# A change to a kernel

A Trainium2 kernel in raw Bass. Each change is traced through the code before it is run; then its result is given, and at the end why.

## The inputs

From the reference program:

~~~python
D_MODEL = 1024
BATCH = 1
SEQ = 1024
DEPTH = 1
DEC_BATCH = 8
DEC_SEQ = 4
PAST_LEN = 4096
PAGE_SIZE = 128
HEAD_DIM = 64
ATT_WIDTH = D_MODEL // 2
ATT_HEADS = ATT_WIDTH // HEAD_DIM
ATT_BRANCHES = ((128, 1), (512, 4), (2048, 16))
ATT_WINDOW = max(w for w, _ in ATT_BRANCHES)
ATT_SCALE = HEAD_DIM ** -0.5
HGRN_WIDTH = D_MODEL // 2
HGRN_DK = 128
HGRN_DV = 128
HGRN_HEADS = HGRN_WIDTH // HGRN_DK
HGRN_CHUNK = 64
MIX_WIDTH = ATT_WIDTH + HGRN_WIDTH
IN_SPLITS = (ATT_WIDTH, ATT_WIDTH, ATT_WIDTH, HGRN_WIDTH, HGRN_WIDTH, HGRN_WIDTH, HGRN_WIDTH)
IN_COLS = sum(IN_SPLITS)
N_KEYS = 128
N_EXPERTS = N_KEYS * N_KEYS
PEER_HEADS = 8
PEER_DKEY = 256
PEER_TOPK = 16
PEER_BLOCK = 128
EPS = 1e-6
kernel_name = "hybrid_dilated_attn_hgrn2_peer_step"
_drawn_inputs = setup_inputs
def setup_inputs(seed: int = 0) -> dict:
    key = jax.random.key(seed)
    ks = jax.random.split(key, 20)
    f32 = jnp.float32
    win_buf = min(ATT_WINDOW, PAST_LEN)
    nrm = lambda k, shape, s: jax.random.normal(k, shape, f32) * s
    return {
        "x_prompt": nrm(ks[0], (BATCH, SEQ, D_MODEL), 1.0),
        "x_sample": nrm(ks[1], (DEC_BATCH, DEC_SEQ, D_MODEL), 1.0),
        "cache_k_win": nrm(ks[2], (DEPTH, DEC_BATCH, win_buf, ATT_HEADS, HEAD_DIM), 1.0),
        "cache_v_win": nrm(ks[3], (DEPTH, DEC_BATCH, win_buf, ATT_HEADS, HEAD_DIM), 1.0),
        "state_hgrn": nrm(ks[4], (DEPTH, DEC_BATCH, HGRN_HEADS, HGRN_DK, HGRN_DV), 0.5),
        "norm1_w": 1.0 + nrm(ks[5], (DEPTH, D_MODEL), 0.02),
        "w_in": nrm(ks[6], (DEPTH, D_MODEL, IN_COLS), D_MODEL ** -0.5),
        "hgrn_norm_w": 1.0 + nrm(ks[7], (DEPTH, HGRN_DV), 0.02),
        "hgrn_lb_logits": nrm(ks[8], (DEPTH + 1, HGRN_WIDTH), 0.1),
        "w_out": nrm(ks[9], (DEPTH, MIX_WIDTH, D_MODEL), MIX_WIDTH ** -0.5),
        "norm2_w": 1.0 + nrm(ks[10], (DEPTH, D_MODEL), 0.02),
        "peer_wq": nrm(ks[11], (DEPTH, D_MODEL, PEER_HEADS * PEER_DKEY), D_MODEL ** -0.5),
        "peer_sub_keys": nrm(ks[12], (DEPTH, PEER_HEADS, 2, N_KEYS, PEER_DKEY // 2), (PEER_DKEY // 2) ** -0.5),
        "peer_u": nrm(ks[13], (DEPTH, N_EXPERTS, D_MODEL), D_MODEL ** -0.5),
        "peer_v": nrm(ks[14], (DEPTH, N_EXPERTS, D_MODEL), 0.5),
        "norm_f_w": 1.0 + nrm(ks[15], (D_MODEL,), 0.02),
    }
def setup_inputs(seed=0):
    import zlib
    import numpy as np
    out = dict(_drawn_inputs(seed))
    spreads = {}
    factors = {}
    for name, (base, spread) in spreads.items():
        noise = np.random.default_rng([zlib.crc32(name.encode()), seed]).standard_normal(out[name].shape)
        drawn = base * np.exp(spread * noise) if base else spread * noise
        out[name] = __import__('jax').numpy.asarray(drawn.astype(out[name].dtype))
    for name, factor in factors.items():
        out[name] = (out[name] * factor).astype(out[name].dtype)
    return out
~~~

## The kernel

This version passes the check below. Parts that the changes do not touch are left out, as marked.

~~~python
from contextlib import ExitStack
import concourse.bass as bass
from concourse import mybir
F32 = mybir.dt.float32
F16 = mybir.dt.float16
I32 = mybir.dt.int32
U32 = mybir.dt.uint32
ALU = mybir.AluOpType
ACT = mybir.ActivationFunctionType
AX = mybir.AxisListType
P = 128
D = 1024
DC = D // P
SEQ = 1024
SB, ST = 8, 4
NS = SB * ST
T = SEQ + NS
TT = SEQ // P
SL = 352
NSL = T // SL
H, DH = 8, 64
G, DK = 4, 128
NB = 2048
EPS = 1e-6
EXPERTS = 16384
PH, PK, TOPK = 8, 128, 16
# ... lines 27 to 30 left out
NCOL = NKEY + NS
CH = 32
NCH = SEQ // CH
FQ, FK, FHQ, FHF, FHG = range(5)
# ... lines 35 to 53 left out
W_SCALE = 16.0
# ... lines 55 to 67 left out
def shift_window(sp, x, n, windows_shifted):
    name, b, quarter = ("k", "v")[n % 2], n // 8, n // 2 % 4
# ... lines 70 to 73 left out
class Rows:
    def __init__(self, nc, c, m, x, half, name):
        sem = lambda n: c.enter_context(nc.semaphore(f"{name}_{n}"))
        self.half, self.table = half, x["experts"]
        self.slots, self.sums, self.row = m["row_slots"], m["row_sums"], m["x_row"]
        self.index, self.weight = m["row_index"], m["row_weight"]
        self.dots, self.acts, self.scaled = m["row_dots"], m["row_acts"], m["row_scaled"]
# ... lines 81 to 89 left out
    def dot(self, dve, k):
# ... lines 91 to 96 left out
        dve.tensor_tensor_reduce(self.slots[:, s, 0:D], self.slots[:, s, 0:D], self.row, 1.0, 0.0,
                                 ALU.mult, ALU.add, self.dots[:, s:s + 1]).then_inc(self.dot_ready, 1)
    def scale(self, act, k):
# ... lines 100 to 105 left out
        act.activation(self.scaled[:, s:s + 1], self.acts[:, s:s + 1], ACT.Copy,
                       scale=self.weight[:, self.half, k:k + 1]).then_inc(self.scale_ready, 1)
    def add(self, dve, k):
# ... lines 109 to 113 left out
        dve.scalar_tensor_tensor(out=total, in0=self.slots[:, s, D:2 * D], scalar=self.scaled[:, s:s + 1], in1=total,
                                 op0=ALU.mult, op1=ALU.add).then_inc(self.row_added, 1)
def flat(ap):
    return ap.rearrange("p a b -> p (a b)")
def build(nc, x):
    with ExitStack() as whole:
        arena = whole.enter_context(nc.sbuf_tensor("arena", [P, WORDS], F32))
        psum = whole.enter_context(nc.psum_tensor("psum", [P, 8, 512], F32))
        consts = whole.enter_context(nc.sbuf_tensor("consts", [P, 288], F32))
        def at(word, *shape):
            n = 1
            for s in shape:
                n *= s
            v = arena[:, word:word + n]
            if len(shape) == 2:
                v = v.rearrange("p (a b) -> p a b", a=shape[0])
            if len(shape) == 3:
                v = v.rearrange("p (a b c) -> p a b c", a=shape[0], b=shape[1])
            return v
# ... lines 133 to 159 left out
def project_in(nc, x, m, kv_out, windows_shifted, bias_loaded):
    psum, xn, feat, at = m["psum"], m["xn"], m["feat"], m["at"]
    parts = xn.bitcast(F16).rearrange("p c (k t) -> p c k t", k=2)
    with ExitStack() as c:
        sem = lambda n: nc.alloc_semaphore(name=n)
        word = W0
# ... lines 166 to 181 left out
        squared = sem("squared")
# ... lines 183 to 194 left out
        def _(sp):
# ... lines 196 to 205 left out
            sp.dma_start(m["bias"], x["bias_prompt"]).then_inc(bias_loaded, 16)
# ... lines 207 to 212 left out
        def _(pool):
            pool.memset(m["ones"], 1.0).then_inc(consts_ready, 1)
            pool.memset(m["ident"], 0.0).then_inc(consts_ready, 1)
# ... lines 216 to 219 left out
            pool.memset(m["eps"], EPS).then_inc(consts_ready, 1)
# ... lines 221 to 224 left out
        def _(act):
            for q in range(DC):
# ... lines 227 to 229 left out
                act.activation(sq[:, q % 2, :], xn[:, q, :], ACT.Square).then_inc(squared, 1)
# ... lines 231 to 235 left out
            for s in range(NSL):
                last = act.activation(rstd[:, s * SL:(s + 1) * SL], psum[:, s, 0:SL], ACT.Sqrt,
                                      bias=m["eps"], scale=1.0 / D)
# ... lines 239 to 250 left out
        def _(pe):
            pe.wait_ge(consts_ready, 6)
            for q in range(DC):
                pe.wait_ge(squared, q + 1)
# ... lines 255 to 293 left out
        def _(dve):
# ... lines 295 to 322 left out
            with dve.Fori(0, 5) as i:
                for p in range(2):
                    for j in range(2):
                        dve.wait_ge(group_ready, i * 4 + 2 * p + j + 1)
                        dve.sem_inc(settled["dve"], 1)
                        for s in range(NSL):
                            last = dve.tensor_scalar(
                                m["arena"][:, bass.ds(F0 + i * (4 * T) + (2 * p + j) * T + s * SL, SL)],
                                psum[:, 3 * j + s, 0:SL], kscale[:, bass.ds(i, 1)], None, ALU.mult)
# ... lines 332 to 334 left out
            for i in range(2):
                for p in range(2):
                    for t in range(9):
# ... lines 338 to 340 left out
                        dst = (m["v"], m["hi"])[i]
# ... lines 342 to 345 left out
def attend_prompt(nc, x, m, kv_out, windows_shifted, bias_loaded):
    psum, at = m["psum"], m["at"]
    with ExitStack() as c:
        sem = lambda n: nc.alloc_semaphore(name=n)
        word = W0
        bias = m["bias"]
        probs = at(word, 2, SEQ); word += 2 * SEQ
        turned = at(word, 2, SEQ); word += 2 * SEQ
# ... lines 354 to 359 left out
        inv = at(word, 2, 2); word += 4
# ... lines 361 to 369 left out
        out_copied = sem("out_copied")
# ... lines 371 to 376 left out
        before = [sum(pieces[:n]) for n in range(BLOCKS + 1)]
# ... lines 378 to 385 left out
        def _(pe):
            for turns in range(H // 2 // PAIRS):
                def scores(n):
                    pair, half, i = n // (2 * TT), n % 2, tile[n]
                    r = slice(64 * half, 64 * half + 64)
# ... lines 391 to 398 left out
                def turn(n):
                    i = tile[n]
                    pe.wait_ge(exp_ready, turns * BLOCKS + n + 1)
                    for b in range(pieces[n]):
                        pe.wait_ge(piece_copied, turns * PIECES + before[n] + b + SPARE - 1)
                        for k in range(4 * b, min(i + 1, 4 * b + 4)):
                            last = pe.transpose(psum[:, 4 + (before[n] + b) % 2, (k % 4) * P:(k % 4 + 1) * P],
                                                probs[:, n % 2, k * P:(k + 1) * P], m["ident"])
                        last.then_inc(piece_ready, 1)
                def values(n):
                    pair, half, i = n // (2 * TT), n % 2, tile[n]
                    pe.wait_ge(piece_copied, turns * PIECES + before[n + 1] + SPARE)
                    pe.wait_ge(out_copied, turns * TILES + n // 2 + 1)
                    for k in range(i + 1):
                        last = pe.matmul(psum[64 * half:64 * half + 64, 6 + n // 2 % 2, 0:P],
                                         at(V0 + k * 512 + turns * (PAIRS * P) + pair * P + 64 * half, 64),
# ... lines 415 to 417 left out
                    pe.matmul(psum[64 * half:64 * half + 64, 6 + n // 2 % 2, P:2 * P], m["ones"][:, 0:64],
# ... lines 419 to 428 left out
        def _(dve):
            dve.sem_inc(scores_read, 2)
            dve.wait_ge(bias_loaded, 16)
            for turns in range(H // 2 // PAIRS):
                def add_bias(n):
# ... lines 434 to 437 left out
                    dve.tensor_tensor_reduce(probs[:, n % 2, 0:width], scores[:, 0:width],
                                             bias[:, SEQ - width:SEQ], 1.0, LOWEST, ALU.add, ALU.max,
# ... lines 440 to 443 left out
                def share(n):
                    dve.wait_ge(exp_ready, turns * BLOCKS + n + 1)
                    dve.wait_ge(values_ready, turns * BLOCKS + n + 1)
                    dve.reciprocal(inv[:, n // 2 % 2, n % 2:n % 2 + 1], total[:, n // 2 % 2, n % 2:n % 2 + 1])
                    dve.drain()
                    dve.tensor_scalar(shares[:, n % 2, :], m["ident"], inv[:, n // 2 % 2, n % 2:n % 2 + 1], None,
                                      ALU.mult).then_inc(share_ready, 1)
                def scale_out(t):
# ... lines 452 to 455 left out
                    dve.tensor_tensor(at(XT0 + i * P + pair * T + turns * (PAIRS * T), P), psum[:, 6 + t % 2, 0:P],
                                      spread[:, t % 2, :], ALU.mult).then_inc(out_copied, 1)
# ... lines 458 to 466 left out
        def _(act):
            act.sem_inc(piece_copied, SPARE)
            act.sem_inc(out_copied, 2)
            act.sem_inc(values_ready, 2)
            for turns in range(H // 2 // PAIRS):
                def exps(n):
                    width = (tile[n] + 1) * P
                    act.wait_ge(max_ready, turns * BLOCKS + n + 1)
                    act.activation(probs[:, n % 2, 0:width], probs[:, n % 2, 0:width], ACT.Exp,
                                   bias=neg_top[:, n % 2, :],
# ... lines 477 to 490 left out
def hgrn(nc, x, m, windows_shifted):
    psum, at, feat, mix, hi = m["psum"], m["at"], m["feat"], m["mix"], m["hi"]
    GT = 4 * T
    with ExitStack() as c:
        sem = lambda n: nc.alloc_semaphore(name=n)
        q, b, gate = feat[:, FHQ, :, :], feat[:, FHF, :, :], feat[:, FHG, :, :]
        word = W0
        k = mix[:, 4:8, :]
        ek = at(word, G, T); word += GT
        causal = at(word, P); word += P
        causal_s = at(word, NS); word += NS
        only = at(word, SB); word += SB
        hnorm = at(word, 1); word += 1
        carry = at(word, G, NCH + 1); word += G * (NCH + 1)
        carry_s = at(word, 2, G * SB).rearrange("p a (g b) -> p a g b", g=G); word += 2 * G * SB
        state = at(word, 4, G, P); word += 4 * G * P
        sum_state = at(word, 2, G, P); word += 2 * G * P
# ... lines 508 to 515 stand in the diff
        k_tok = at(V0, 9, 512)
        hi_only = m["arena"][0:NS, W0:W0 + SB * 512].rearrange("p (b n) -> p b n", b=SB)
        loaded = sem("hgrn_loaded")
        step_act = sem("hgrn_act")
        step_dve = sem("hgrn_dve")
        keys_scaled = sem("hgrn_keys_scaled")
        turn_ready = sem("hgrn_turn_ready")
        turn_copied = sem("hgrn_turn_copied")
        pair_ready = sem("hgrn_pair_ready")
        masked_ready = sem("hgrn_masked_ready")
        masked_used = sem("hgrn_masked_used")
        update_ready = sem("hgrn_update_ready")
        update_read = sem("hgrn_update_read")
        state_ready = sem("hgrn_state_ready")
# ... lines 530 to 536 stand in the diff
        half_mixed = sem("half_mixed")
        part_added = sem("part_added")
        part_stored = [sem(f"part_stored{i}") for i in range(2)]
        block = c.enter_context(nc.Block())
        @block.sync
        def _(sp):
            for dst, name in ((causal, "causal"), (causal_s[0:NS], "causal_s"), (only[0:NS], "only"),
                              (hnorm, "hgrn_norm"), (state_s, "state")):
# ... lines 545 to 554 left out
            sp.wait_ge(step_dve, 1)
            sp.dma_start(w_half, x["w_out"][:, 0:4, :]).then_inc(w_half_loaded, 16)
            for t in range(9):
                rows = P if t < TT else NS
                sp.wait_ge(part_added, t + 1)
                sp.dma_start(x["h_part"][t * P:t * P + rows, :], part_tile[0:rows, t % 2, :]).then_inc(part_stored[t % 2], 16)
                if t + 2 < 9:
                    load_x(t + 2)
# ... lines 563 to 572 stand in the diff
            act.activation(ek, eq, ACT.Exp, scale=-1.0).then_inc(step_act, 1)
            act.drain()
            act.activation(eq, eq, ACT.Exp)
            act.activation(carry[:, :, 1:], carry[:, :, 1:], ACT.Exp)
            act.activation(carry_s, carry_s, ACT.Exp).then_inc(step_act, 1)
            for t in range(9):
# ... lines 579 to 584 stand in the diff
                if n >= 4:
                    act.wait_ge(out_ready, n - 3)
                for g in range(G):
# ... lines 588 to 595 stand in the diff
            for t in range(9):
                rows = P if t < TT else NS
                if t >= 2:
                    pe.wait_ge(turn_copied, t - 1)
                for g in range(G):
                    last = pe.transpose(psum[0:rows, t % 2, g * P:(g + 1) * P], k[:, g, t * P:t * P + rows],
                                        m["ident"])
                last.then_inc(turn_ready, 1)
            pe.wait_ge(turn_copied, 9)
# ... lines 605 to 616 stand in the diff
                    rows = slice(CH * j, CH * j + CH)
                    for g in range(G):
# ... lines 619 to 624 stand in the diff
                    if t == 0:
                        pe.wait_ge(w_half_loaded, 16)
                    else:
                        pe.wait_ge(part_added, t)
                for s in range(2):
                    last = pe.matmul(psum[0:rows, s, :], mix[:, q, t * P:t * P + rows], w_half[:, q, s * 512:(s + 1) * 512],
                                     start=q == 0, stop=q == 3)
                if q == 3:
                    last.then_inc(half_mixed, 1)
            pairs_and_updates(0)
            for t in range(TT):
                if t + 1 < TT:
                    pairs_and_updates(t + 1)
# ... lines 638 to 643 stand in the diff
                last.then_inc(masked_used, 1)
                for j in range(4):
                    n = 4 * t + j
                    pe.wait_ge(state_ready, n + 1)
                    for g in range(G):
                        last = pe.matmul(psum[:, 3, g * P + CH * j:g * P + CH * j + CH], state[:, n % 4, g, :],
                                         q[:, g, n * CH:n * CH + CH], start=False, stop=j == 3,
# ... lines 651 to 665 stand in the diff
                          masked[0:NS, g, 0:NS], start=g == 0, stop=False, skip_group_check=True)
            pe.wait_ge(step_dve, 3)
            for g in range(G):
                for s in range(SB):
                    last = pe.matmul(psum[:, 3, g * NS + ST * s:g * NS + ST * s + ST], state_s[:, g, s, :],
                                     q[:, g, SEQ + ST * s:SEQ + ST * s + ST], start=False, stop=s == SB - 1,
                                     skip_group_check=True)
            last.then_inc(out_ready, 1)
            for n in range(2 * G):
                g, half = divmod(n, 2)
                if n < 4:
                    pe.wait_ge(update_read, 4 * NCH)
                else:
                    pe.wait_ge(update_read, 4 * NCH + n - 3)
                last = pe.matmul(psum[:, 4 + n % 4, :].rearrange("p (b v) -> p b v", b=4),
# ... lines 681 to 702 stand in the diff
            mid, mid_s = CH // 2 - 1, ST // 2 - 1
            chunks = b[:, :, 0:SEQ].rearrange("p g (n c) -> p g n c", c=CH)
            chunks_s = b[:, :, SEQ:T].rearrange("p g (n c) -> p g n c", c=ST)
            for g in range(G):
                dve.tensor_tensor(eq[:, g, 0:SEQ].rearrange("p (n c) -> p n c", c=CH), chunks[:, g],
                                  chunks[:, g, :, mid:mid + 1].broadcast_to([P, NCH, CH]), ALU.subtract)
                dve.tensor_tensor(eq[:, g, SEQ:T].rearrange("p (n c) -> p n c", c=ST), chunks_s[:, g],
                                  chunks_s[:, g, :, mid_s:mid_s + 1].broadcast_to([P, SB, ST]), ALU.subtract)
            dve.drain()
            ends = eq[:, :, 0:SEQ].rearrange("p g (n c) -> p g n c", c=CH)[:, :, :, CH - 1]
            ends_s = eq[:, :, SEQ:T].rearrange("p g (n c) -> p g n c", c=ST)[:, :, :, ST - 1]
            dve.tensor_copy(carry[:, :, NCH], ends[:, :, NCH - 1])
            dve.memset(carry[:, :, 0], 1.0)
            dve.tensor_tensor(carry[:, :, 1:NCH], ends[:, :, 0:NCH - 1], chunks[:, :, 1:NCH, mid], ALU.add)
            dve.tensor_copy(carry_s[:, 0], chunks_s[:, :, :, mid_s])
            dve.tensor_copy(carry_s[:, 1], ends_s)
            dve.drain()
            dve.tensor_scalar(eq, eq, 40.0, -40.0, ALU.min, ALU.max)
            dve.drain().then_inc(step_dve, 1)
            dve.wait_ge(step_act, 1)
            dve.memset(sum_state[:, 0], 0.0)
            dve.tensor_tensor(k, k, ek, ALU.mult)
            dve.drain().then_inc(keys_scaled, 1)
            dve.wait_ge(step_act, 2)
# ... lines 727 to 735 stand in the diff
                dve.wait_ge(part_loaded[t % 2], 16 * (t // 2 + 1))
                if t >= 2:
                    dve.wait_ge(part_stored[t % 2], 16 * (t // 2))
                dve.tensor_tensor(part_tile[0:rows, t % 2, :], x_part[0:rows, t % 2, :],
                                  psum[0:rows, 0:2, :].rearrange("p a b -> p (a b)"), ALU.add).then_inc(part_added, 1)
            for t in range(TT):
                dve.wait_ge(pair_ready, t + 1)
                if t >= 1:
                    dve.wait_ge(masked_used, t)
                dve.tensor_tensor(masked, psum[:, 2, :].rearrange("p (g t) -> p g t", g=G),
                                  causal.unsqueeze(1).broadcast_to([P, G, P]), ALU.mult).then_inc(masked_ready, 1)
                for j in range(4):
                    n = 4 * t + j
                    dve.wait_ge(update_ready, n + 1)
                    if n >= 1:
                        dve.wait_ge(update_read, G * n)
                        dve.wait_ge(state_ready, n)
                    for g in range(G):
                        dve.scalar_tensor_tensor(out=sum_state[:, (n + 1) % 2, g, :], in0=sum_state[:, n % 2, g, :],
# ... lines 755 to 807 stand in the diff
    ROUND = 4
    with ExitStack() as c:
        sem = lambda n: c.enter_context(nc.semaphore(n))
        word = W0
        q_apart = at(word, 4 * SB, NS).rearrange("p (c b) r -> p c b r", c=4); word += 4 * SB * NS
        k_new = at(word, 4, NS); word += 4 * NS
        bias = at(word, 2, NCOL); word += 2 * NCOL
# ... lines 815 to 817 left out
        top = at(word, 2, 1); neg_top = at(word + 2, 2, 1); total = at(word + 4, 2, 1); inv = at(word + 6, 2, 1)
# ... lines 819 to 822 left out
        f, k, silus = feat[:, FHF, :, :], mix[:, 4:8, :], (feat[:, FHQ, :, :], feat[:, FHG, :, :])
        word = F0 + 4 * NKEY + KT * 512
        resets = at(word, T); word += T
        logits = at(word, 2, G); word += 2 * G
        lbt = at(word, 8, G); word += 8 * G
        assert word <= F0 + 8 * T
# ... lines 829 to 840 left out
        turn_ready = sem("sample_turn_ready")
# ... lines 842 to 847 left out
        def _(sp):
            sp.dma_start(bias, x["bias_sample"]).then_inc(constants_loaded, 16)
# ... lines 850 to 866 left out
            for b in range(ROUND, SB):
                load_keys(b)
            for b in range(2, SB):
                load_vals(b)
        @block.gpsimd
        def _(pool):
            pool.memset(q_apart, 0.0).then_inc(zeroed, 1)
            pool.tensor_copy(k_new, feat[:, FK, :, SEQ:T]).then_inc(new_ready, 1)
        @block.tensor
        def _(pe):
# ... lines 877 to 888 left out
            def turn(r):
# ... lines 890 to 892 left out
                for k in range(KT + 1):
                    cols = P if k < KT else NS
                    last = pe.transpose(psum[0:cols, 4 + k // 4, (k % 4) * P:(k % 4 + 1) * P],
                                        probs[:, r, k * P:k * P + cols], m["ident"])
                last.then_inc(turn_ready, 1)
# ... lines 898 to 906 left out
            def turn_out(r):
                pe.wait_ge(out_read, r + 1)
                for q in range(4):
                    last = pe.transpose(psum[:, 2 * r, q * P:(q + 1) * P], out_tok[:, q * P:(q + 1) * P], m["ident"])
                last.then_inc(out_turned, 1)
            pe.wait_ge(new_ready, 9)
            for b in range(SB):
# ... lines 914 to 920 left out
        def _(dve):
            dve.wait_ge(zeroed, 1)
            for h in range(H):
                r = slice(64 * (h % 2), 64 * (h % 2) + 64)
                dve.tensor_copy(q_apart[r, h // 2, :, ST * h:ST * h + ST],
                                feat[r, FQ, h // 2, SEQ:T].rearrange("p (b i) -> p b i", b=SB)).then_inc(new_ready, 1)
# ... lines 927 to 933 left out
            dve.tensor_tensor(lbt[:, 3, :], lbt[:, 1, :], lbt[:, 2, :], ALU.add)
            dve.drain()
            dve.reciprocal(lbt[:, 4, :], lbt[:, 3, :])
# ... lines 937 to 939 left out
            dve.tensor_scalar(lbt[:, 6, :], lbt[:, 5, :], -1.0, 1.0, ALU.mult, ALU.add)
            dve.drain()
            dve.wait_ge(decay_act, 2)
            for g in range(G):
                dve.tensor_scalar(f[:, g, :], f[:, g, :], lbt[:, 6, g:g + 1], lbt[:, 5, g:g + 1], ALU.mult, ALU.add)
            dve.drain()
            dve.tensor_scalar(k, f, -1.0, 1.0, ALU.mult, ALU.add)
            dve.drain().then_inc(decay_dve, 1)
            def sum_decays():
                dve.wait_ge(decay_act, 3)
                for g in range(G):
                    dve.tensor_tensor_scan(f[:, g, :], resets, f[:, g, :], 0.0, ALU.mult, ALU.add)
                dve.drain()
            def add_bias(r):
                dve.wait_ge(keys_used, ROUND * r + ROUND)
                scores = psum[:, 2 * r:2 * r + 2, :].rearrange("p a b -> p (a b)")
                dve.tensor_tensor_reduce(probs[:, r, :], scores[:, 0:NCOL], bias[:, r, :], 1.0, LOWEST,
                                         ALU.add, ALU.max, top[:, r, :])
                dve.drain()
                dve.tensor_scalar(neg_top[:, r, :], top[:, r, :], -1.0, None, ALU.mult).then_inc(max_ready, 1)
            def normalize(r):
                dve.wait_ge(exp_ready, r + 1)
                dve.reciprocal(inv[:, r, :], total[:, r, :])
                dve.drain()
                dve.tensor_scalar(probs[:, r, :], probs[:, r, :], inv[:, r, :], None,
                                  ALU.mult).then_inc(probs_ready, 1)
            def write_out(r):
# ... lines 967 to 971 left out
                new = slice(SEQ + ROUND * ST * r, SEQ + ROUND * ST * (r + 1))
                for h in range(H):
                    rows, q = slice(64 * (h % 2), 64 * (h % 2) + 64), h // 2
                    own = psum[rows, 2 * r, q * P:(q + 1) * P].rearrange("p (b h i) -> p b h i", b=ROUND, h=H)
                    dve.tensor_copy(mix[rows, q, new].rearrange("p (b i) -> p b i", b=ROUND),
                                    own[:, :, h, :]).then_inc(out_done, 1)
            add_bias(0)
            normalize(0)
            sum_decays()
            add_bias(1)
            normalize(1)
# ... lines 983 to 986 left out
        def _(act):
# ... lines 988 to 991 left out
            def copy_turned(r):
                act.wait_ge(turn_ready, r + 1)
# ... lines 994 to 1011 left out
def project_out(nc, x, m):
    psum, at, arena, mix = m["psum"], m["at"], m["arena"], m["mix"]
# ... lines 1014 to 1016 left out
    def tile_of(part, rows_part, t, b):
        cols = P if t < TT else NS
# ... lines 1019 to 1021 left out
    with ExitStack() as c:
        sem = lambda n: c.enter_context(nc.semaphore(n))
        scores = at(0, 9, HALVES * PK)
        word = DC * T
# ... lines 1026 to 1050 left out
        turn_ready = sem("normed_turned")
# ... lines 1052 to 1060 left out
        stored = sem("scores_stored")
# ... lines 1062 to 1064 left out
        def _(sp):
# ... lines 1066 to 1086 left out
            def store_scores(i):
                sp.wait_ge(score_copied, i * 6 + 3 + 6)
                sp.dma_start(x["scores"][:, :, bass.ds(i * 2 * PK, 2 * PK)],
                             arena[:, 0:9 * HALVES * PK].rearrange("p (t n) -> p t n", t=9)[
                                 :, :, bass.ds(i * 2 * PK, 2 * PK)]).then_inc(stored, 16)
# ... lines 1092 to 1099 left out
            sp.wait_ge(stored, 16 * PH)
# ... lines 1101 to 1106 left out
        def _(pe):
# ... lines 1108 to 1118 left out
            def turn(t):
# ... lines 1120 to 1126 left out
                last.then_inc(turn_ready, 1)
# ... lines 1128 to 1168 left out
        def _(dve):
# ... lines 1170 to 1179 left out
            for t in range(9):
# ... lines 1181 to 1185 left out
                dve.tensor_tensor(h_tile[0:rows, t % 2, :], x_tile[0:rows, t % 2, :],
                                  psum[0:rows, 2 * (t % 2):2 * (t % 2) + 2, :].rearrange("p a b -> p (a b)"),
                                  ALU.add).then_inc(added, 1)
# ... lines 1189 to 1191 left out
                if t >= 2:
                    dve.wait_ge(turn_ready, t - 1)
# ... lines 1194 to 1234 left out
        def _(act):
            for t in range(9):
# ... lines 1237 to 1240 left out
                act.activation(ms[0:rows, t:t + 1], ms[0:rows, t:t + 1], ACT.Sqrt, bias=m["eps"][0:rows],
                               scale=1.0 / D).then_inc(rms_ready, 1)
                act.wait_ge(turn_ready, t + 1)
# ... lines 1244 to 1266 left out
HALF = P // 2
def gate_units():
    units, group = [], 0
    for tile, first in [(TT, 17)] + [(t, 16 * t - 8) for t in range(2, TT)]:
        rows = NS if tile == TT else P
        for token in range(0, rows, 8):
            half = 0 if tile == TT else 1 + 2 * (tile - 2) + token // HALF
# ... lines 1274 to 1284 left out
def expert_inputs(nc, x, m, expert_loaded, expert_gates_loaded):
    psum, at = m["psum"], m["at"]
# ... lines 1287 to 1294 left out
    with ExitStack() as c:
        sem = lambda n: c.enter_context(nc.semaphore(n))
        word = 0
# ... lines 1298 to 1308 left out
        gate = at(word, PH, 16); iota_i = at(word, P).bitcast(I32); word += P
# ... lines 1310 to 1621 left out
        def _(act):
# ... lines 1623 to 1627 left out
            def low_hots(unit):
                act.wait_ge(picks_copied, order[unit["tile"]] + 1)
                turned = turned_picks[:, order[unit["tile"]] % 2]
                for i in range(4 * unit["groups"]):
# ... lines 1632 to 1634 left out
                    last = act.activation(hots[:, unit["buffer"], i, 2, :], hots[:, unit["buffer"], i, 1, :], ACT.Copy,
                                          scale=turned[:, 4, token:token + 1])
                    if i % 4 == 3:
                        last.then_inc(low_hots_ready, 1)
            def copy_gates(unit):
                for j in range(unit["groups"]):
                    g, token = unit["group"] + j, unit["token"] + 4 * j
                    act.wait_ge(gates_ready, g + 1)
                    half, in_half = unit["half"], token % HALF
                    if in_half == 0 and half >= 2:
                        act.wait_ge(gates_stored, 16 * STORES * (half - 1))
# ... lines 1646 to 1649 left out
            for n in range(PK):
# ... lines 1651 to 1661 left out
                act.activation(acts[:, n % 2, :].rearrange("p (k n) -> p k n", k=2),
                               psum[:, 2 * (n % 2):2 * (n % 2) + 2, 0:SLD], ACT.Gelu,
                               scale=1.0 / W_SCALE).then_inc(gelu_done, 1)
                for j in range(len(TILES)):
                    if TOP_STEPS[j][EXP_PIECE] == n:
                        rows = NS if TILES[j] == TT else P
                        act.wait_ge(gate_ready, j + 1)
                        act.activation(gate[0:rows], gate[0:rows], ACT.Exp).then_inc(exp_done, 1)
            for k in TICKS[PK - 1]:
                rows_of.scale(act, k)
def expert_outputs(nc, x, m, windows_shifted, loaded, gates_loaded):
    psum, at = m["psum"], m["at"]
    GROUPS = PK // PER
    with ExitStack() as c:
        sem = lambda n: c.enter_context(nc.semaphore(n))
        v, acts, gates = slots = expert_slots(at)
        h_tile = at(0, 9, D)
        word = PER * (D + 3 * TD)
# ... lines 1680 to 1706 left out
        summed = sem("y_summed")
# ... lines 1708 to 1713 left out
        def _(sp):
# ... lines 1715 to 1724 left out
            sp.dma_start(h_tile[:, 0:TT, :], x["h"][0:SEQ, :].rearrange("(t p) d -> p t d", p=P)).then_inc(h_loaded, 16)
            sp.dma_start(h_tile[0:NS, TT, :], x["h"][SEQ:T, :]).then_inc(h_loaded, 16)
# ... lines 1727 to 1740 left out
        def _(pe):
# ... lines 1742 to 1757 left out
            for t in range(2, 9):
                rows = P if t < TT else NS
                at0 = (t - 2) * P
                if t >= 4:
                    pe.wait_ge(summed, t - 1)
# ... lines 1763 to 1767 left out
        def _(dve):
# ... lines 1769 to 1796 left out
            def add_chunk(n):
# ... lines 1798 to 1800 left out
                dve.tensor_tensor(y, y, psum[:, b:b + 2, 0:SLD], ALU.add).then_inc(chunk_added, 1)
# ... lines 1802 to 1829 left out
            for t in range(9):
# ... lines 1831 to 1833 left out
                if t < 2:
                    dve.tensor_tensor(y_tile[:, t, :], m["row_sums"][:, t, :], h_tile[:, t, :], ALU.add).then_inc(summed, 1)
                else:
                    dve.wait_ge(turned, t - 1)
                    dve.scalar_tensor_tensor(out=y_tile[0:rows, t % 4, :],
                                             in0=psum[0:rows, 2 * (t % 2):2 * (t % 2) + 2, :].rearrange("p a b -> p (a b)"),
                                             scalar=1.0 / H_SCALE, in1=h_tile[0:rows, t, :],
                                             op0=ALU.mult, op1=ALU.add).then_inc(summed, 1)
# ... lines 1842 to 1845 left out
        def _(act):
# ... lines 1847 to 1858 left out
            for t in range(9):
                rows = P if t < TT else NS
                act.wait_ge(summed, t + 1)
                act.activation(junk[0:rows], y_tile[0:rows, t % 4, :], ACT.Square, accum_out=ms[0:rows, t:t + 1])
                act.drain()
                act.activation(ms[0:rows, t:t + 1], ms[0:rows, t:t + 1], ACT.Sqrt, bias=m["eps"][0:rows],
                               scale=1.0 / D).then_inc(rms_ready, 1)
# ... lines 1866 to 1967 left out
~~~

## The check

Each version is built for the chip and then run in the instruction-level simulator with its race detector on. The run must end, and the outputs must be finite and agree with the reference within bounds. A version can fail by a data race, a semaphore race, a deadlock, NaN or inf, wrong values, a read of memory that it has not written, or a refusal by the build. The simulator fills memory that was never written with NaN and refuses most reads of bytes that still belong to an earlier tile.

## Change 1, to the kernel above

~~~diff
--- before.py
+++ after.py
@@ -508,8 +508,9 @@
         masked = at(word, G, P); word += G * P
         x_part = at(word, 2, D); word += 2 * D
         part_tile = at(word, 2, D); word += 2 * D
+        root = at(word, 2, G * P); word += 2 * G * P
+        inv = at(word, G * P); word += G * P
         assert word <= WORDS, word
-        mean = ek[:, 0, :]
         eq = at(F0, G, T)
         state_s = at(F0 + GT, G, SB * P).rearrange("p g (b v) -> p g b v", b=SB)
         w_half = at(F0 + FHF * GT, 4, D)
@@ -530,7 +531,11 @@
         out_ready = sem("hgrn_out_ready")
         out_copied = sem("hgrn_out_copied")
         squared = sem("hgrn_squared")
-        scaled = sem("hgrn_scaled")
+        summed = sem("hgrn_summed")
+        rooted = sem("hgrn_rooted")
+        normalized = sem("hgrn_normalized")
+        final_ready = sem("hgrn_final_ready")
+        state_s_ready = sem("hgrn_state_s_ready")
         stored = sem("hgrn_stored")
         w_half_loaded = sem("w_out_half_loaded")
         part_loaded = [sem(f"x_part_loaded{i}") for i in range(2)]
@@ -563,10 +568,12 @@
                 shift_window(sp, x, SHIFTS - 9 + t, windows_shifted)
             for i in range(2):
                 sp.wait_ge(part_stored[i], 16 * (5 - i))
-            sp.wait_ge(step_dve, 4)
+            sp.wait_ge(final_ready, 1)
             sp.dma_start(x["hgrn_p"], sum_state[:, NCH % 2]).then_inc(stored, 16)
-            sp.dma_start(x["hgrn_s"], state_s).then_inc(stored, 16)
-            sp.wait_ge(stored, 32)
+            for g in range(G):
+                sp.wait_ge(state_s_ready, g + 1)
+                sp.dma_start(x["hgrn_s"][:, g], state_s[:, g]).then_inc(stored, 16)
+            sp.wait_ge(stored, 16 * (1 + G))
         @block.scalar
         def _(act):
             act.wait_ge(step_dve, 1)
@@ -579,6 +586,18 @@
                 rows = P if t < TT else NS
                 act.wait_ge(turn_ready, t + 1)
                 act.copy(k_tok[0:rows, t, :], psum[0:rows, t % 2, :]).then_inc(turn_copied, 1)
+            def square(t):
+                cols = P if t < TT else NS
+                act.wait_ge(out_ready, min(4 * t + 4, 4 * TT + 1))
+                act.activation(eq[:, :, t * P:t * P + cols], psum[:, 3, 0:G * cols].rearrange("p (g t) -> p g t", g=G),
+                               ACT.Square).then_inc(squared, 1)
+            def take_root(t):
+                cols = G * P if t < TT else G * NS
+                act.wait_ge(summed, t + 1)
+                if t >= 2:
+                    act.wait_ge(normalized, t - 1)
+                act.activation(root[:, t % 2, 0:cols], psum[:, 2, 0:cols], ACT.Sqrt, bias=m["eps"],
+                               scale=1.0 / DK).then_inc(rooted, 1)
             for n in range(NCH):
                 if n >= 1:
                     act.wait_ge(update_read, G * n)
@@ -588,8 +607,16 @@
                     last = act.activation(state[:, n % 4, g, :], sum_state[:, n % 2, g, :], ACT.Copy,
                                           scale=carry[:, g, n:n + 1])
                 last.then_inc(state_ready, 1)
-            act.wait_ge(step_dve, 5)
-            act.activation(mean, mean, ACT.Sqrt).then_inc(step_act, 1)
+                if n >= 5 and n % 4 == 1:
+                    t = n // 4 - 1
+                    if t >= 1:
+                        take_root(t - 1)
+                    square(t)
+            take_root(TT - 2)
+            square(TT - 1)
+            take_root(TT - 1)
+            square(TT)
+            take_root(TT)
         @block.tensor
         def _(pe):
             pe.wait_ge(keys_scaled, 1)
@@ -605,12 +632,6 @@
             pe.wait_ge(step_dve, 2)
             def pairs_and_updates(t):
                 tok = slice(t * P, (t + 1) * P)
-                if t >= 1:
-                    pe.wait_ge(masked_ready, t)
-                for g in range(G):
-                    last = pe.matmul(psum[:, 2, g * P:(g + 1) * P], k[:, g, tok], q[:, g, tok],
-                                     start=True, stop=True)
-                last.then_inc(pair_ready, 1)
                 for j in range(4):
                     if t >= 1:
                         pe.wait_ge(update_read, G * (4 * t + j - 3))
@@ -619,6 +640,19 @@
                         last = pe.matmul(psum[:, 4 + j, g * P:(g + 1) * P], k_tok[rows, t, g * P:(g + 1) * P],
                                          hi[rows, t, g * P:(g + 1) * P], start=True, stop=True)
                     last.then_inc(update_ready, 1)
+                if t >= 1:
+                    pe.wait_ge(masked_ready, t)
+                if t >= 3:
+                    pe.wait_ge(rooted, t - 2)
+                for g in range(G):
+                    last = pe.matmul(psum[:, 2, g * P:(g + 1) * P], k[:, g, tok], q[:, g, tok],
+                                     start=True, stop=True)
+                last.then_inc(pair_ready, 1)
+            def sum_squares(t):
+                cols = P if t < TT else NS
+                pe.wait_ge(squared, t + 1)
+                pe.matmul(psum[:, 2, 0:G * cols].rearrange("p (g t) -> p g t", g=G), m["ones"],
+                          eq[:, :, t * P:t * P + cols], start=True, stop=True).then_inc(summed, 1)
             def half_mix(t, q):
                 rows = P if t < TT else NS
                 if q == 0:
@@ -638,6 +672,7 @@
                 pe.wait_ge(masked_ready, t + 1)
                 if t >= 1:
                     pe.wait_ge(out_copied, t)
+                    pe.wait_ge(squared, t)
                 for g in range(G):
                     last = pe.matmul(psum[:, 3, g * P:(g + 1) * P], hi[:, t, g * P:(g + 1) * P], masked[:, g, :],
                                      start=g == 0, stop=False, skip_group_check=True)
@@ -651,15 +686,21 @@
                                          skip_group_check=True)
                     last.then_inc(out_ready, 1)
                     half_mix(t, j)
-            for quarter in range(4):
-                half_mix(TT, quarter)
+                    if j == 1 and t >= 1:
+                        if t + 1 < TT:
+                            pe.wait_ge(masked_ready, t + 2)
+                        sum_squares(t - 1)
             tok = slice(SEQ, T)
             pe.wait_ge(masked_ready, TT)
+            pe.wait_ge(rooted, TT - 1)
             for g in range(G):
                 last = pe.matmul(psum[0:NS, 2, g * NS:(g + 1) * NS], k[:, g, tok], q[:, g, tok],
                                  start=True, stop=True)
             last.then_inc(pair_ready, 1)
+            for quarter in range(4):
+                half_mix(TT, quarter)
             pe.wait_ge(masked_ready, TT + 1)
+            sum_squares(TT - 1)
             pe.wait_ge(out_copied, TT)
             for g in range(G):
                 pe.matmul(psum[:, 3, g * NS:(g + 1) * NS], hi[0:NS, TT, g * P:(g + 1) * P],
@@ -681,22 +722,9 @@
                                  k_tok[0:NS, TT, g * P:(g + 1) * P],
                                  hi_only[:, 4 * half:4 * half + 4, g * P:(g + 1) * P], start=True, stop=True)
                 last.then_inc(update_ready, 1)
-            pe.wait_ge(squared, 1)
-            pe.wait_ge(update_read, G * NCH + 2 * G)
-            for s in range(NSL):
-                for g in range(G):
-                    last = pe.matmul(psum[32 * g:32 * g + 32, 4 + s, 0:SL], m["ones"][:, 0:32],
-                                     eq[:, g, s * SL:(s + 1) * SL], start=True, stop=True)
-            last.then_inc(turn_ready, 1)
-            pe.wait_ge(step_dve, 6)
-            pe.wait_ge(part_added, 9)
-            for g in range(G):
-                if g >= 2:
-                    pe.wait_ge(scaled, g - 1)
-                for s in range(NSL):
-                    last = pe.matmul(psum[:, 4 * (g % 2) + s, 0:SL], masked[:, g, :],
-                                     mean[:, s * SL:(s + 1) * SL], start=True, stop=True)
-                last.then_inc(turn_ready, 1)
+                if n == 3:
+                    pe.wait_ge(rooted, TT)
+                    sum_squares(TT)
         @block.vector
         def _(dve):
             dve.wait_ge(loaded, 16 * 5)
@@ -727,9 +755,25 @@
             dve.tensor_tensor(q, q, eq, ALU.mult)
             dve.drain().then_inc(step_dve, 1)
             def copy_out(t):
-                dve.wait_ge(out_ready, 4 * t + 4)
-                dve.tensor_copy(mix[:, 4:8, t * P:(t + 1) * P],
-                                psum[:, 3, :].rearrange("p (g t) -> p g t", g=G)).then_inc(out_copied, 1)
+                cols = P if t < TT else NS
+                dve.wait_ge(out_ready, min(4 * t + 4, 4 * TT + 1))
+                dve.scalar_tensor_tensor(out=mix[:, 4:8, t * P:t * P + cols],
+                                         in0=psum[:, 3, 0:G * cols].rearrange("p (g t) -> p g t", g=G), scalar=hnorm,
+                                         in1=gate[:, :, t * P:t * P + cols],
+                                         op0=ALU.mult, op1=ALU.mult).then_inc(out_copied, 1)
+            def normalize(t):
+                cols = P if t < TT else NS
+                dve.wait_ge(rooted, t + 1)
+                dve.reciprocal(inv[:, 0:G * cols], root[:, t % 2, 0:G * cols])
+                dve.drain()
+                o = mix[:, 4:8, t * P:t * P + cols]
+                dve.tensor_tensor(o, o, inv[:, 0:G * cols].rearrange("p (g t) -> p g t", g=G),
+                                  ALU.mult).then_inc(normalized, 1)
+            def prepare_sample(g):
+                dve.tensor_tensor(state_s[:, g], state_s[:, g], carry_s[:, 0, g].unsqueeze(2).broadcast_to([P, SB, P]),
+                                  ALU.mult)
+                for s in range(2 * g, 2 * g + 2):
+                    dve.tensor_scalar(hi_only[:, s, :], hi[0:NS, TT, :], only[0:NS, s:s + 1], None, ALU.mult)
             def add_part(t):
                 rows = P if t < TT else NS
                 dve.wait_ge(half_mixed, t + 1)
@@ -755,53 +799,44 @@
                                                  scalar=carry[:, g, n:n + 1], in1=psum[:, 4 + j, g * P:(g + 1) * P],
                                                  op0=ALU.mult, op1=ALU.add).then_inc(update_read, 1)
                     if j == 0 and t >= 1:
+                        if t >= 2:
+                            normalize(t - 2)
                         copy_out(t - 1)
                         add_part(t - 1)
+                if 1 <= t < 1 + G:
+                    prepare_sample(t - 1)
+                if t == G:
+                    dve.drain().then_inc(step_dve, 1)
+            dve.wait_ge(pair_ready, TT + 1)
+            dve.wait_ge(masked_used, TT)
+            dve.tensor_tensor(masked[0:NS, :, 0:NS], psum[0:NS, 2, 0:P].rearrange("p (g t) -> p g t", g=G),
+                              causal_s[0:NS].unsqueeze(1).broadcast_to([NS, G, NS]), ALU.mult).then_inc(masked_ready, 1)
             copy_out(TT - 1)
             add_part(TT - 1)
-            add_part(TT)
+            normalize(TT - 2)
             dve.wait_ge(update_read, G * NCH)
             for g in range(G):
                 final = sum_state[:, NCH % 2, g, :]
                 dve.tensor_scalar(final, final, carry[:, g, NCH:NCH + 1], None, ALU.mult)
-            dve.wait_ge(masked_used, TT)
-            dve.wait_ge(pair_ready, TT + 1)
-            dve.tensor_tensor(masked[0:NS, :, 0:NS], psum[0:NS, 2, 0:P].rearrange("p (g t) -> p g t", g=G),
-                              causal_s[0:NS].unsqueeze(1).broadcast_to([NS, G, NS]), ALU.mult).then_inc(masked_ready, 1)
-            dve.tensor_tensor(state_s, state_s, carry_s[:, 0].unsqueeze(3).broadcast_to([P, G, SB, P]), ALU.mult)
-            for s in range(SB):
-                dve.tensor_scalar(hi_only[:, s, :], hi[0:NS, TT, :], only[0:NS, s:s + 1], None, ALU.mult)
-            dve.drain().then_inc(step_dve, 1)
-            dve.wait_ge(out_ready, 4 * TT + 1)
-            dve.tensor_copy(mix[:, 4:8, SEQ:T],
-                            psum[:, 3, 0:P].rearrange("p (g t) -> p g t", g=G)).then_inc(out_copied, 1)
+            dve.drain().then_inc(final_ready, 1)
+            add_part(TT)
+            normalize(TT - 1)
+            copy_out(TT)
             for n in range(2 * G):
                 g, half = divmod(n, 2)
                 dve.wait_ge(update_ready, NCH + n + 1)
                 dve.tensor_tensor(state_s[:, g, 4 * half:4 * half + 4, :], state_s[:, g, 4 * half:4 * half + 4, :],
                                   psum[:, 4 + n % 4, :].rearrange("p (b v) -> p b v", b=4),
                                   ALU.add).then_inc(update_read, 1)
-            dve.drain()
-            dve.tensor_tensor(state_s, state_s, carry_s[:, 1].unsqueeze(3).broadcast_to([P, G, SB, P]), ALU.mult)
-            dve.drain().then_inc(step_dve, 1)
-            dve.tensor_tensor(eq, mix[:, 4:8, :], mix[:, 4:8, :], ALU.mult)
-            for g in range(G):
-                dve.tensor_copy(masked[:, g, :], m["ident"][:, 32 * g:32 * g + 1].broadcast_to([P, P]))
-            dve.drain().then_inc(squared, 1)
-            dve.scalar_tensor_tensor(out=mix[:, 4:8, :], in0=mix[:, 4:8, :], scalar=hnorm, in1=gate,
-                                     op0=ALU.mult, op1=ALU.mult)
-            dve.wait_ge(turn_ready, 10)
-            dve.tensor_scalar(mean.rearrange("p (k n) -> p k n", k=NSL), psum[:, 4:4 + NSL, 0:SL], 1.0 / DK, EPS,
-                              ALU.mult, ALU.add)
-            dve.drain().then_inc(step_dve, 1)
-            dve.wait_ge(step_act, 3)
-            dve.reciprocal(mean, mean)
-            dve.drain().then_inc(step_dve, 1)
-            for g in range(G):
-                dve.wait_ge(turn_ready, 10 + g + 1)
-                o = mix[:, 4 + g, :].rearrange("p (k n) -> p k n", k=NSL)
-                dve.tensor_tensor(o, o, psum[:, 4 * (g % 2):4 * (g % 2) + NSL, 0:SL], ALU.mult).then_inc(scaled, 1)
-            dve.wait_ge(scaled, G)
+                if n == 6:
+                    normalize(TT)
+                if half:
+                    dve.drain()
+                    dve.tensor_tensor(state_s[:, g], state_s[:, g],
+                                      carry_s[:, 1, g].unsqueeze(2).broadcast_to([P, SB, P]),
+                                      ALU.mult).then_inc(state_s_ready, 1)
+            dve.wait_ge(normalized, 9)
+            dve.wait_ge(state_s_ready, G)
 def attend_sample(nc, x, m):
     psum, at, feat, mix = m["psum"], m["at"], m["feat"], m["mix"]
     KT = NKEY // P
~~~

### Trace

1. Hunks in diff order.
- Allocation: `root` (1024 words) and `inv` (512) are added after `part_tile`; `mean`, an alias of `ek`, goes.
- Semaphores: `scaled` goes; `summed`, `rooted`, `normalized`, `final_ready`, `state_s_ready` arrive.
- sync: `hgrn_p` waits on `final_ready`; `hgrn_s` is stored in four pieces.
- scalar: `square` reads bank 3 and writes `eq`; `take_root` reads bank 2 and writes `root`. Both are threaded into the 32-chunk loop.
- tensor: updates now precede pairs; `sum_squares` writes bank 2; new waits on `rooted` and `squared`; the sample half mix moves; the old norm tail goes.
- vector: `copy_out` multiplies by `hnorm` and `gate`; `normalize` and `prepare_sample` are new; the tail is reordered.

2. Space. From `W0`: 4224+128+32+8+1+132+64+2048+1024+512+2048+2048 = 12269 words before, 13805 after. `W0` and `WORDS` are in left-out lines, so the total against `assert word <= WORDS` cannot be formed. Nothing printed shows a refusal.

3. Arithmetic. The old path squared the raw output, took sum/DK + EPS, rooted, inverted, and multiplied `mix * hnorm * gate`. The new `square` takes raw bank 3, `take_root` uses `scale=1.0 / DK` with `m["eps"]`, and `copy_out` applies `hnorm` and `gate`. An all-ones stationary operand gives each column's sum on every partition, so the removed selector matrix is not needed. `m["ones"]` must be 128 wide for `root` on all partitions. Its allocation is left out; `consts` has 288 columns, room for 128+128. Columns agree: (g, t) order in bank 2, `root`, `inv` and the view of `mix`.

4. Operands. The moving operand is [128, 4, 128], 512 columns, one bank. `copy_out` has one PSUM tensor input and one SBUF tensor input, within the limit of one PSUM tensor in the Trainium skill's PSUM page. `carry_s[:, 0, g]` is [P, 8]; `unsqueeze(2)` broadcasts to [P, 8, 128], matching `state_s[:, g]`. Legal.

5. Can Tensor stall in the new order? At iteration t it runs `pairs_and_updates(t + 1)`, whose last update waits `update_read` >= 4(4t+4), all chunks of tile t. Vector's chunk 4t+3 needs `state_ready` 4t+3, so Scalar index 4t+2, which needs `out_ready` 4t-1. Tensor has given 4t. For t=3: 15 needed state signals, `out_ready` 11 needed, 12 given. It closes provided the inserted calls do not block.

6. Inserted calls, middle trip t=3. Vector after chunk 12 runs `normalize(1)`, needing `rooted` 2. Scalar at n=13 runs `take_root(1)`, needing `summed` 2, from `sum_squares(1)` in Tensor iteration 2. Scalar n=13 itself needs `update_read` 52, which chunk 12 gave before `normalize`. Does `sum_squares(1)` block? It waits `masked_ready` 4, the mask for tile 3; Vector reaches that after tile 2, whose chunk 11 needs only `out_ready` 8. It also waits `squared` 2, from Scalar n=9, which needs `out_ready` 8, given by iteration 1. No cycle.

7. First trips: n=5 runs `square(0)` needing `out_ready` 4; Tensor iteration 1 waits `squared` 1 and `out_copied` 1, both reachable after chunk 4. `normalize` starts at t=2. Pair 3 waits `rooted` 1, from n=9, needing `update_read` 36, chunk 8 of tile 2, whose update was issued already. Closed.

8. Last trips. The loop makes squares 0 to 6 and roots 0 to 5; the tail adds roots 6, 7, 8 and squares 7, 8. Tensor after the loop waits `rooted` 7: root 6 needs `summed` 7 (iteration 7) and `normalized` 5 (tile 6). The sample pair gives `pair_ready` 9; Vector masks it, giving `masked_ready` 9, then copies tile 7 and adds part 7, so `half_mix(TT, 0)` finds `part_added` 8. `sum_squares(7)` needs `squared` 8 and feeds root 7. At n == 3, `rooted` 8 and `squared` 9 come from Scalar without waiting on the update loop: root 7 needs `normalized` 6, square 8 needs `out_ready` 33. Root 8 needs `summed` 9 and `normalized` 7, the latter from `normalize(6)` ahead of the loop. Vector's `normalize(8)` at n == 6 then closes. Totals: `normalized` 9, `state_s_ready` 4, `stored` 80.

9. Bank 2 users. In iteration t: pair t+1, then `sum_squares(t-1)` after `masked_ready` t+2. Pair t+2 waits `rooted` t, so sum t-1 has been read. Does iteration 7 overwrite sum 5 unread, with no pair between? `sum_squares(6)` waits only `squared` 7. Scalar issues `take_root(5)` before `square(6)` at n=29, and the PSUM page calls that queue strict FIFO; `squared` 7 comes from the later instruction. Next, the sample pair waits `rooted` 7, sum 7 follows `masked_ready` 9, sum 8 waits `rooted` 8. Closed, with iteration 7 resting on Scalar order.

10. Bank 3. Tensor waits both `out_copied` t and `squared` t before overwriting it; for the sample `out_copied` 8 and `squared` 8 precede. No write meets a reader. But `square(t)` and `copy_out(t)` both wait the same `out_ready` and may read bank 3 together. The PSUM page says Scalar and Vector reads of one bank × quadrant collide on silicon. Nothing in the code orders them. Both only read; the stated check is a simulator race detector, and whether it counts two reads as a conflict is not shown. This is the remaining risk.

11. `eq` reuse. Its values are last read by `tensor_tensor(q, q, eq...)`, drained before `step_dve` 2; Scalar's first square follows `out_ready` 4, after Tensor's wait for that. Tensor reads the square after `squared`. `w_half` lies over `b`, not over `eq`, `state_s` or `gate`.

12. `mix` reuse. `k` is `mix[:, 4:8, :]`. `copy_out(t)` waits for the output of tile t, issued after pair t on Tensor; matmuls complete in order. Sample columns are written after `out_ready` 33. `half_mix` reads only groups 0 to 3.

13. `root` and `inv`. `take_root(t)` waits `normalized` t-1, freeing slot t % 2. Inside `normalize`, a drain separates `reciprocal` from the multiply and also covers the earlier `copy_out` write. Between successive calls, chunk self-waits on `update_read` or drains finish the previous reader of `inv`.

14. Sample preparation. `prepare_sample(0..3)` runs at t=1..4, covers `hi_only` rows 0 to 7, and the drain at t=4 makes `step_dve` 3, which Tensor awaits before `state_s`. `hi_only` takes 4096 words inside dead `ek`. Each final `state_s[:, g]` multiply follows both halves and a drain; Tensor's reads ended before `out_ready` 33, awaited in `copy_out(TT)`. The final DMA waits follow.

15. `sum_state[:, 0]` is finalised after `update_read` 128; Scalar's last read of that slot, index 30, precedes `state_ready` 31, awaited by chunk 31. The new semaphores each have one incrementing source; `stored` is awaited only at its full sum.

16. No deadlock, stale value or unordered write was found. The riskiest new access is `sum_squares` in bank 2, closed by `pe.wait_ge(rooted, t - 2)` and, in iteration 7, by Scalar order. The shared read of bank 3 and the unseen `WORDS` leave doubt. The forecast is a pass.

Verdict before the run: it passes the check (chance of passing: 77 in 100).

### Result

The version failed with a data race.

~~~text
PsumBankConflict: PSUM bank conflict (core 0): Activation READ(psum) and the earlier DVE READ(psum) both use PSUM bank 3, partitions 0-31, and nothing orders them: the earlier instruction is DVE instruction #608 and engine Activation is only synchronized with DVE instructions through #607.
Prior Instruction I-5497 : DVE TensorScalarPtr wait:S[hgrn_out_ready]>=4 out=[dt.float32@arena_set+4224:[[52880, 128], [1056, 4], [1, 128]]] in=[dt.float32@psum_set+1536:[[4096, 128], [1, 512]], dt.float32@arena_set+43176:[[52880, 128], [1, 1]], dt.float32@arena_set+25344:[[52880, 128], [1056, 4], [1, 128]]] op0=AluOpType.mult reverse0=False op1=AluOpType.mult reverse1=False apply_transpose=False is_tensor_scalar_addr=False is_scalar_tensor_tensor=True is_tensor_tensor_scan=False negate_second_output=False  update:S[hgrn_out_copied]++1
Current Instruction I-4604 : ACT Activation wait:S[hgrn_out_ready]>=4 out=[dt.float32@arena_set+8448:[[52880, 128], [1056, 4], [1, 128]]] in=[dt.float32@psum_set+1536:[[4096, 128], [1, 512]], 0, 1, 0] func=ActivationFunctionType.Square  update:S[hgrn_squared]++1
~~~

## Trying a fix

Step 10 found this fault: DVE instruction #608 in `copy_out(0)` and the Activation Square in `square(0)` both read bank 3 after `hgrn_out_ready` >= 4. Activation is synchronized only through DVE #607. `square` must wait for `out_copied` t + 1; its place in Scalar's order already follows `take_root`.

~~~diff
--- before.py
+++ after.py
@@ -590,4 +590,5 @@
                 cols = P if t < TT else NS
                 act.wait_ge(out_ready, min(4 * t + 4, 4 * TT + 1))
+                act.wait_ge(out_copied, t + 1)
                 act.activation(eq[:, :, t * P:t * P + cols], psum[:, 3, 0:G * cols].rearrange("p (g t) -> p g t", g=G),
                                ACT.Square).then_inc(squared, 1)
~~~

The wait puts every `copy_out(t)` read of bank 3 before `square(t)`. The new risk is a deadlock: `copy_out(t)` follows `normalize(t - 1)`, whose `rooted` t comes from `take_root(t - 1)`, issued before `square(t)`. In the tail, `copy_out(7)` needs root 6 and `copy_out(8)` root 7, both issued earlier. Tensor already waits for both reads. The unseen width of `m["ones"]`, `WORDS` and a fault hidden behind the first keep some doubt. Chance of passing: 87 in 100.

The patched version passed the check.

The pass confirms that the added wait removes the reported conflict and causes no deadlock; the patched version was not run on a chip. It cures the fault by putting each square after its copy. The kept `out_ready` wait is redundant, since `copy_out` waits for the same count. What it gives up is the freedom of the two bank-3 reads to overlap or to run in the other order.

## Why change 1 failed

The deciding rule is in the Trainium skill's PSUM page: two different engines may not access one bank and quadrant at the same time, reads against reads included. Tensor's waits protect both reads from the next write, not from each other.

On a chip, overlapping reads raise `PSUM_COLLISION` and mostly return wrong data, so harm is possible whenever they overlap (not run). Before change 1 only Vector read the bank-3 output; the squares came from `mix`.

The trace in hindsight. Step 10 found the exact pair, wrote "Nothing in the code orders them", and cited the rule that Scalar and Vector reads collide. It then set the fault aside with "whether it counts two reads as a conflict is not shown". The printed check fails a version by a data race, and the PSUM page says that two engines reading one bank and quadrant at once collide, so the unordered pair should have been forecast as a failure. Quoting the two waits for t=0, both `out_ready` >= 4, beside `update_read` 20, which Vector's chunk 4 completes and which is issued before `copy_out(0)`, would have confirmed that the pair is unordered.

The last step is false where it forecasts a pass. Its sentence "No deadlock, stale value or unordered write was found" names writes as the only unordered accesses looked for, and so leaves out the unordered pair of reads that step 10 had found. It also ranked `sum_squares` in bank 2 as the riskiest access, above bank 3.

The counts in steps 2 and 5 to 9 hold on recount, and the bank-2 ordering of step 9 is unchanged in the patched version.

To carry over. When a change gives a PSUM bank a second reader on another engine, in the same 32-partition quadrant, check that the two reads are ordered with each other as well as with the next write. Two waits on one producer's semaphore do not do that.
